# A change to a kernel

A Trainium2 kernel in raw Bass. Each change is traced through the code before it is run; then its result is given, and at the end why.

## The inputs

From the reference program:

~~~python
D_MODEL = 1024
BATCH = 1
SEQ = 256
DEPTH = 2
GLA_HEADS = 4
GLA_DK = 128
GLA_DV = 128
GLA_LOWRANK = 16
GLA_GATE_NORM = 16.0
GLA_CHUNK = 64
MOBA_HEADS = 8
MOBA_HD = 64
MOBA_BLOCK = 256
MOBA_TOPK = 3
MOBA_QCHUNK = 64
ROPE_THETA = 10000.0
MLSTM_HEADS = 4
MLSTM_DQK = 64
MLSTM_DV = 128
MLSTM_CHUNK = 64
MLSTM_CONV = 4
D_FF = 4 * D_MODEL
N_BRANCH = 3
EPS = 1e-6
GLA_K = GLA_HEADS * GLA_DK
GLA_V = GLA_HEADS * GLA_DV
MOBA_W = MOBA_HEADS * MOBA_HD
MLSTM_QK = MLSTM_HEADS * MLSTM_DQK
MLSTM_V = MLSTM_HEADS * MLSTM_DV
IN_SPLITS = (GLA_K, GLA_K, GLA_V, GLA_V, GLA_LOWRANK,
             MOBA_W, MOBA_W, MOBA_W,
             MLSTM_QK, MLSTM_QK, MLSTM_V, MLSTM_V, MLSTM_HEADS, MLSTM_HEADS,
             N_BRANCH * D_MODEL)
D_IN = sum(IN_SPLITS)
DEPTH_2 = 1
N_HEADS = 8
QK_NOPE_DIM = 64
QK_ROPE_DIM = 32
V_HEAD_DIM = 64
Q_LORA_RANK = 256
KV_LORA_RANK = 256
ATTN_WIDTH = N_HEADS * V_HEAD_DIM
Q_BLOCK = 128
FOURIER_GROUPS = 8
FOURIER_GROUP_DIM = 64
N_ADA = 6
def setup_inputs(seed=0):
    out = dict(first_inputs(seed))
    for name, value in second_inputs(seed + 1).items():
        if name != "x":
            out[name + "_2"] = value
    return out
def setup_inputs(seed=0):
    import zlib
    import numpy as np
    out = dict(_drawn_inputs(seed))
    spreads = {}
    factors = {'gla_a_b': 8.0,
     'gla_norm_g': 5.998,
     'moba_qn_g': 8.0,
     'moba_kn_g': 8.0,
     'mlstm_i_b': 8.0,
     'mlstm_norm_g': 6.968,
     'gate_b': 8.0,
     'b_ada_2': 6.652,
     'g_norm_mix_2': 8.0,
     'g_q_lat_2': 8.0,
     'g_kv_lat_2': 8.0,
     'w_uq_2': 8.0,
     'w_uk_2': 8.0,
     'b_gates_2': 8.0,
     'g_norm_ffn_2': 8.0,
     'b_router_group_2': 8.0,
     'b_router_expert_2': 8.0,
     'g_norm_final_2': 7.956,
     'b_ada_final_2': 2.842}
    for name, (base, spread) in spreads.items():
        noise = np.random.default_rng([zlib.crc32(name.encode()), seed]).standard_normal(out[name].shape)
        drawn = base * np.exp(spread * noise) if base else spread * noise
        out[name] = __import__('jax').numpy.asarray(drawn.astype(out[name].dtype))
    for name, factor in factors.items():
        out[name] = (out[name] * factor).astype(out[name].dtype)
    return out
~~~

## The kernel

This version passes the check below. Parts that the changes do not touch are left out, as marked.

~~~python
from contextlib import ExitStack
import numpy as np
import concourse.bass as bass
from concourse import mybir
F32 = mybir.dt.float32
F32R = mybir.dt.float32r
BF16 = mybir.dt.bfloat16
U8 = mybir.dt.uint8
I32 = mybir.dt.int32
ALU = mybir.AluOpType
ACT = mybir.ActivationFunctionType
AX_X = mybir.AxisListType.X
P = 128
T = 256
NT = T // P
D = 1024
KD = D // P
DEPTH = 2
L = 64
NC = T // L
W = 512
EPS = 1e-6
NEG = -1e30
FF_CHUNKS = 4 * D // W
# ... lines 25 to 36 left out
LAYER_UNITS = 16 * 2 + 6 + 4 + 4 * FF_CHUNKS
BLOCK2_UNITS = 12 + 2 + 4 + 4
DENSE_UNITS = DEPTH * LAYER_UNITS + BLOCK2_UNITS
UNITS = DENSE_UNITS + 3 * EXPERTS
DENSE_HALVES, HALVES = 2 * DENSE_UNITS, 2 * UNITS
HID_BASE = 2 * DEPTH * FF_CHUNKS
SORT_BASE = KD // 2 * (2 * DEPTH + 2)
# ... lines 44 to 60 left out
B2_AT, B2_N = offsets(B2_COLS)
CONST_AT, CONST_N = offsets(CONST_COLS)
MOE_AT, MOE_N = offsets(MOE_COLS)
LOW, HIGH, MID, SPARE = (4, 5), (0, 1), (2, 3), (6, 7)
PAIRED = [(4 * (g // 2) + g % 2, 4 * (g // 2) + g % 2 + 2) for g in range(H8 // 2)]
SIGNALS = """
dve act pool
hi lo used
landed0 landed1 landed2 landed3
ld_x ld_const ld_small ld_c ld_gate ld_rows ld_dft ld_ada0 ld_ada1 st_out
ones_set
rows_squared rows_mean rows_rsqrt row0_scaled row1_scaled
norm_turned norm_hi norm_lo
narrow_hi narrow_lo narrow_sum narrow_read narrow_turned
acc0 evac0 evac1 gate_sum gate_done
gla_up gla_abs gla_log gla_cum gla_exp gla_turned gla_scaled gla_kt gla_ke gla_at gla_masked
gla_kv gla_state gla_out gla_copied gla_var gla_rs gla_silu gla_y
rope_sq rope_var rope_scaled rope_done
moba_turned moba_qk
sm_score sm_max sm_exp sm_turned sm_copied sm_weighed sm_out
ml_set ml_turned ml_filled ml_conv ml_abs ml_log ml_w2 ml_iw ml_em ml_exp ml_spread ml_spread_read ml_cols
ml_kturned ml_kw ml_vx ml_kv ml_state ml_q ml_pick ml_gap ml_decay ml_score ml_weighed
ml_out ml_var ml_rs ml_o ml_y
br_turned br_hi br_lo br_prod br_sum
mix_turned mix_hi mix_lo x_sum
ff_relu ff_hid hid_turned hid_hi hid_lo
# ... lines 87 to 93 stand in the diff
ot_turned ot_copied y_hi y_lo
fin_row
""".split()
class Line:
    def __init__(self, e, sems, own):
        self.e, self.sems, self.own = e, sems, own
        self.told, self.passed, self.before = {}, {}, None
        self.half = 0
    def wait_ge(self, sem, value):
        if value > self.passed.get(sem, 0):
            self.e.wait_ge(self.sems[sem], value)
            self.passed[sem] = value
    def in_turn(self):
        if self.before:
            self.wait_ge(*self.before)
    def tell(self, ins, sem=None, chain=True):
        sem = sem or self.own
        ins.then_inc(self.sems[sem], 1)
        self.told[sem] = self.told.get(sem, 0) + 1
        if chain:
            self.before = (sem, self.told[sem])
class Pe(Line):
    def mm(self, out, lhsT, rhs, start=True, stop=True, sem=None):
        ins = self.e.matmul(out, lhsT, rhs, start=start, stop=stop, skip_group_check=True)
        if sem:
            ins.then_inc(self.sems[sem], 1)
    def turn(self, out, in_, ident, sem=None):
        ins = self.e.transpose(out, in_, ident)
        if sem:
            ins.then_inc(self.sems[sem], 1)
class Scalar(Line):
    def act(self, out, in_, func=ACT.Copy, sem=None, chain=True, **kw):
        if chain:
            self.in_turn()
        self.tell(self.e.activation(out, in_, func, **kw), sem, chain)
class Vector(Line):
    def tt(self, out, a, b, op, sem=None, chain=True):
        if chain:
            self.in_turn()
        self.tell(self.e.tensor_tensor(out, a, b, op), sem, chain)
    def ts(self, out, a, s1, s2, op0, op1=None, sem=None):
        self.in_turn()
        if op1 is None:
            self.tell(self.e.tensor_scalar(out, a, s1, None, op0), sem)
        else:
            self.tell(self.e.tensor_scalar(out, a, s1, s2, op0, op1), sem)
    def stt(self, out, a, s, b, op0, op1, sem=None):
        self.in_turn()
        self.tell(self.e.scalar_tensor_tensor(out=out, in0=a, scalar=s, in1=b, op0=op0, op1=op1), sem)
    def copy(self, out, a, sem=None):
        self.in_turn()
        self.tell(self.e.tensor_copy(out, a), sem)
    def reduce(self, out, a, op, sem=None, negate=None):
        self.in_turn()
        self.tell(self.e.tensor_reduce(out, a, AX_X, op, negate=negate), sem)
    def recip(self, out, a, sem=None):
        self.in_turn()
        self.tell(self.e.reciprocal(out, a), sem)
    def fill(self, out, v, sem=None):
        self.in_turn()
        self.tell(self.e.memset(out, v), sem)
    def scan(self, out, a, b, op0, op1, sem=None):
# ... lines 156 to 161 stand in the diff
CHUNKS = (0, 4, 1, 7, 5, 2, 8, 3, 6, 9) + tuple(range(10, 16))
PLACE = {c: n for n, c in enumerate(CHUNKS)}
CHUNK_HALVES = KD // 2
STREAM = CHUNK_HALVES * len(CHUNKS)
TURNS = (4, 5, 0)
def turn_banks(place):
    return tuple(TURNS[(NT * place + t) % 3] for t in range(NT))
def layer_order():
    order, step = [], [0]
    pieces = {n: CHUNK_HALVES for n in range(2)}
    def stream(n=1):
        for _ in range(n):
            if step[0] < STREAM:
                order.append("stream")
                step[0] += 1
                continue
            for b in pieces:
                if pieces[b]:
                    if f"turn{b}" in order:
                        order.append(f"branch{b}")
                        pieces[b] -= 1
                    break
    def made(c):
        return c is None or step[0] > CHUNK_HALVES * (PLACE[c] + 1)
    gla = [None] * 4 + [0] * 2 + [1] * 6 + [2] * 3 + [3] * 4
    mlstm = [7] * 11 + [8] * 4 + [9] * 8
# ... lines 188 to 205 left out
def block2_order():
    order, fill = [], ["stream"] * 16 + ["branch"] * 4
    order += ["stream"] * 4 + ["lat", "kr", "stream", "lat", "krturn", "stream", "stream", "latturn", "stream", "qkv"]
    for n in range(6):
        order += (["rot"] if n < 2 else []) + ["fourier", fill.pop(0)]
    for n in range(15):
        order.append("mla")
        if len(fill) > 1:
            order.append(fill.pop(0))
    return order + ["turn"] + fill + ["last"] * 3 + ["mix01", "last"]
ORDER2 = block2_order()
def build_program(nc, wall, wexp, moe, wada, small, gate_b, rows2, consts, dft, pos, c, x_in, out):
    with ExitStack() as ctx:
        def sb(name, shape, dt=F32):
            return ctx.enter_context(nc.sbuf_tensor(name, shape, dt))
# ... lines 221 to 223 left out
        X = sb("X", [P, NT, D])
# ... lines 225 to 234 left out
        cact = sb("cact", [P, KD])
# ... lines 236 to 238 left out
        g_at, G = nc.sbuf_base, sb("G", [P, NT, 3 * D])
        s_at, S = nc.sbuf_base, sb("S", [P, 5632])
        MS = sb("MS", [P, 2592])
        PS = ctx.enter_context(nc.psum_tensor("PS", [P, 8, W], F32))
        sems = {n: ctx.enter_context(nc.semaphore("s_" + n)) for n in SIGNALS}
        Gf = G[:, :, :].rearrange("p t n -> p (t n)")
        ada_rows = Gf[:, 0:4 * D].rearrange("p (c w) -> p c w", w=W)
# ... lines 246 to 266 left out
        xs = S[:, 0:NT * D].rearrange("p (t d) -> p t d", t=NT)
        mix = PR[:, 0:NT * D].rearrange("p (t d) -> p t d", t=NT)
        relu, hid = chunk(0), chunk(1)
        ada_stage, ada_acc = proj(4, 4), proj(8)[:, 0:W]
# ... lines 271 to 284 left out
        def sm_pt(n, g):
            a = S[:, 0:2 * W] if n < DEPTH else Gf[:, 4096:5120]
# ... lines 287 to 314 left out
        gates2 = PR[:, 0:NT * 2 * D].rearrange("p (t n) -> p t n", t=NT)
# ... lines 316 to 323 left out
        mix2 = PR[:, 6144:6144 + NT * D].rearrange("p (t d) -> p t d", t=NT)
# ... lines 325 to 327 left out
        before = MS[:, 1024 + MOE_AT["before"][0]:1024 + MOE_AT["before"][1]]
# ... lines 329 to 333 left out
        xs_hi = rounded("xs_hi", [P, NT, D], s_at, 2048)
        xs_lo = rounded("xs_lo", [P, NT, D], g_at, 4096)
# ... lines 336 to 343 left out
        def load_unit(e, u):
            e.dma_start(stage[:, u % STAGES, :], wall[u:u + 1, :, :].rearrange("o p n -> p (o n)")).then_inc(
                sems[f"landed{u % STAGES}"], 16)
# ... lines 347 to 415 left out
        def norm_dve(v, n):
            v.wait_ge("rows_squared", 2 * n + 2)
            v.ts(st[:, 2:4], st[:, 0:2], 1.0 / D, EPS, ALU.mult, ALU.add, sem="rows_mean")
# ... lines 419 to 425 left out
        def norm_gain_dve(v, n, i):
            v.wait_ge("rows_squared", 2 * n + 2)
            v.ts(st[:, 2:4], st[:, 0:2], 1.0 / D, EPS, ALU.mult, ALU.add, sem="rows_mean")
# ... lines 429 to 431 left out
            for t in range(NT):
                v.stt(xs[:, t, :], X[:, t, :], st[:, 2 + t:3 + t], gain, ALU.mult, ALU.mult, sem="row1_scaled" if t else "row0_scaled")
# ... lines 434 to 450 left out
        def raw_turn_dve(v, n, i, gain):
            for b in (2 * i, 2 * i + 1):
                v.wait_ge("norm_hi", 4 * n + b + 1)
                for k in (2 * b, 2 * b + 1):
                    v.stt(a_lo[:, k, :], PS[:, (SPARE + MID)[b], (k % 2) * T:(k % 2 + 1) * T], gain[:, k:k + 1],
                          r32(a_hi[:, k, :]), ALU.mult, ALU.subtract, sem="norm_lo" if k % 2 else None)
        def mean_dve(v, n):
            v.wait_ge("rows_squared", 2 * n + 2)
            v.ts(st[:, 2:4], st[:, 0:2], 1.0 / D, EPS, ALU.mult, ALU.add, sem="rows_mean")
        def diagonal_dve(v):
            mean_dve(v, 2 * DEPTH)
            v.wait_ge("rows_rsqrt", 2 * DEPTH + 1)
            for t in range(NT):
                v.ts(diag[:, t, :], ident, row_scale(t), None, ALU.mult, sem="row1_scaled" if t else "row0_scaled")
        def diagonal_pe(p):
            p.wait_ge("rows_added", FF_CHUNKS)
# ... lines 467 to 473 left out
        def diagonal_turn_act(a):
            n, shift = 2 * DEPTH, cond[:, 0:8]
# ... lines 476 to 480 left out
        def diagonal_turn_dve(v):
            n, shift = 2 * DEPTH, cond[:, 0:8]
            for b in range(KD // 2):
                v.wait_ge("norm_hi", 4 * n + b + 1)
                for k in (2 * b, 2 * b + 1):
                    v.stt(a_lo[:, k, :], PS[:, (SPARE + MID)[b], (k % 2) * T:(k % 2 + 1) * T], shift[:, k:k + 1],
# ... lines 487 to 491 left out
        def norm_turn_pe(p, n):
            p.wait_ge("ld_const", 16)
            p.wait_ge("row0_scaled", n - 2 * DEPTH + 1)
            p.wait_ge("row1_scaled", n - 2 * DEPTH + 1)
# ... lines 496 to 510 left out
        def norm_turn_dve(v, n, scale, bias=None):
            for b in range(KD // 2):
                v.wait_ge("norm_hi", 4 * n + b + 1)
                for k in (2 * b, 2 * b + 1):
                    ps = PS[:, b, (k % 2) * T:(k % 2 + 1) * T]
                    if bias is None:
                        v.stt(a_lo[:, k, :], ps, scale[:, k:k + 1], r32(a_hi[:, k, :]), ALU.mult, ALU.subtract,
                              sem="norm_lo" if k % 2 else None)
                    else:
                        v.stt(a_lo[:, k, :], ps, bias[:, k:k + 1], r32(a_hi[:, k, :]), ALU.add, ALU.subtract,
# ... lines 521 to 527 left out
        def narrow_groups(use):
            if use < DEPTH:
                return lay("wsm").rearrange("p (k n) -> p k n", k=KD), ((0, 16, 0), (16, MH, 32), (20, MH, 64)), 64 + MH
            name, n = (("wkr", ROPE2), ("wr", 36))[use - DEPTH]
            return b2(name).rearrange("p (k n) -> p k n", k=KD), ((0, n, 0),), n
        def narrow_weights_act(a, use, later=0):
            src, groups, width = narrow_groups(use)
            hi, lo = narrow_views(width)
            a.wait_ge("ld_small", 16 * (min(use, DEPTH) + 1))
# ... lines 537 to 541 left out
            for x, n, row in groups:
                a.act(hi[:, :, row:row + n], src[:, :, x:x + n], sem="narrow_hi" if x + n in (24, ROPE2, 36) else None)
        def narrow_weights_dve(v, use):
            src, groups, width = narrow_groups(use)
            hi, lo = narrow_views(width)
            v.wait_ge("narrow_hi", use + 1)
            for x, n, row in groups:
                v.tt(lo[:, :, row:row + n], src[:, :, x:x + n], r32(hi[:, :, row:row + n]), ALU.subtract,
                     sem="narrow_lo" if x + n in (24, ROPE2, 36) else None)
        def narrow_pe(p, use, norm):
# ... lines 552 to 557 left out
            if use < DEPTH:
# ... lines 559 to 573 left out
        def narrow_tokens_dve(v, use):
            n = narrow_groups(use)[2]
            v.wait_ge("narrow_sum", use + 1)
            v.copy(MS[0:n, 0:T], PS[0:n, 6, 0:T], sem="narrow_read")
            v.wait_ge("narrow_turned", use - DEPTH + 1)
        def sums0(l, n):
            return (16 + 6 + FF_CHUNKS + 1) * l + n
# ... lines 581 to 610 left out
        def stream_dve(v, l):
            for n in range(16):
                banks = turn_banks(n)
                for half in range(CHUNK_HALVES):
# ... lines 615 to 618 left out
                    elif half == CHUNK_HALVES - 1:
# ... lines 620 to 627 left out
                        v.stt(G[:, 0, cols], PS[:, banks[0], :], row_scale(0), G[:, 1, cols], ALU.mult, ALU.add, sem="gate_sum")
                        v.wait_ge("used", v.half + 1)
                        v.stt(G[:, 1, cols], PS[:, banks[1], :], row_scale(1), G[:, 1, cols], ALU.mult, ALU.add, sem="gate_sum")
# ... lines 631 to 635 left out
        def gla_pe(p, l):
# ... lines 637 to 642 left out
            for src in range(2):
                evac_done(p, l, src)
                for b in range(2):
                    if src == 0:
# ... lines 647 to 649 left out
                    for j in range(2):
                        for t in range(NT):
                            p.turn(PS[:, 6 + b, (2 * j + t) * P:(2 * j + t + 1) * P],
                                   chunk(src)[:, t, (2 * b + j) * P:(2 * b + j + 1) * P], ident,
# ... lines 654 to 719 left out
        def gla_dve(v, l):
# ... lines 721 to 723 left out
            v.stt(gE1, gB, -1.0, gB, ALU.mult, ALU.max, sem="gla_abs")
# ... lines 725 to 727 left out
            v.stt(gB, gB, 0.0, gE1, ALU.min, ALU.subtract)
# ... lines 729 to 734 left out
            for src in range(2):
                v.wait_ge("gla_exp", 2 * l + src + 1)
                for b in range(2):
                    v.wait_ge("gla_turned", 4 * l + 2 * src + b + 1)
                    cols = slice(b * W, (b + 1) * W)
                    ps = PS[:, 6 + b, :]
                    if src == 0:
                        v.stt(gE1[:, cols], ps, float(GD) ** -0.5, gE1[:, cols], ALU.mult, ALU.mult, sem="gla_scaled")
# ... lines 743 to 747 left out
            v.fill(gB, 0.0)
            yield
            for t in range(NT):
                v.wait_ge("gla_at", 2 * l + t + 1)
                v.in_turn()
                v.tell(v.e.copy_predicated(heads(gat[:, t, :], GH), gm8[:, :].unsqueeze(1).broadcast_to([P, GH, P]),
                                           heads(PS[:, 6 + t, :], GH)), "gla_masked")
                yield
            for cix in range(NC - 1):
                v.wait_ge("gla_kv", 3 * l + cix + 1)
                bank = 6 + cix % 2
                if cix == 0:
                    v.copy(gS[0], PS[:, bank, :], sem="gla_state")
                else:
                    for h in range(GH):
                        hc = slice(h * P, (h + 1) * P)
                        v.stt(gS[cix][:, hc], gS[cix - 1][:, hc], gdec[:, h * NC + cix:h * NC + cix + 1], PS[:, bank, hc],
# ... lines 765 to 767 left out
            for t in range(NT):
                v.wait_ge("gla_out", 2 * l + t + 1)
                v.copy(gout, PS[:, 6 + t, :], sem="gla_copied")
# ... lines 771 to 891 left out
        def softmax_dve(v, n, dst, scale, causal, score):
# ... lines 893 to 899 left out
            for t in range(NT):
# ... lines 901 to 904 left out
                for g in range(4):
# ... lines 906 to 909 left out
                    if causal:
                        v.wait_ge("sm_turned", at + g - 1)
                        cm = const("cmask")[:, T - keys:T].unsqueeze(1).broadcast_to([P, 2, keys])
                        v.stt(pv, ps, scale, cm, ALU.mult, ALU.add)
# ... lines 914 to 1059 left out
        def mlstm_dve(v, l):
            yield
            v.wait_ge("ml_filled", 2 * l + 2)
            for g in range(4):
                v.ts(qk[:, g, :], pad[:, g, 0:T], conv[:, g, 0:1], None, ALU.mult)
                for j in range(1, 4):
                    v.stt(qk[:, g, :], pad[:, g, j:j + T], conv[:, g, j:j + 1], qk[:, g, :], ALU.mult, ALU.add,
# ... lines 1067 to 1074 left out
            v.stt(mtmp, b_, -1.0, b_, ALU.mult, ALU.max, sem="ml_abs")
            yield
            v.wait_ge("ml_log", l + 1)
            v.stt(mtmp, b_, 0.0, mtmp, ALU.min, ALU.subtract)
# ... lines 1079 to 1084 left out
            v.fill(st[0:MH, 120:121], 0.0)
            v.copy(bl.unsqueeze(2), c4(b_)[:, :, L - 1:L])
# ... lines 1087 to 1093 left out
            v.copy(iwa[:, T:T + 4], st[0:MH, 132:136], sem="ml_iw")
# ... lines 1095 to 1099 left out
            v.copy(st[:, 144:168], PS[:, MID[0], 0:24])
# ... lines 1101 to 1104 left out
            v.fill(vx[:, :, :, MV:MV + 1], 1.0, sem="ml_set")
# ... lines 1106 to 1109 left out
            for cix in range(NC - 1):
                v.wait_ge("ml_kv", 3 * l + cix + 1)
                bank = MID[cix % 2]
                if cix == 0:
                    v.copy(mS[0].rearrange("p g v -> p (g v)"), PS[:, bank, 0:258], sem="ml_state")
                else:
                    for pr in range(2):
                        v.stt(mS[cix][:, pr, :], mS[cix - 1][:, pr, :], iwb[:, pr, T + cix:T + cix + 1],
                              PS[:, bank, pr * 129:(pr + 1) * 129], ALU.mult, ALU.add, sem="ml_state" if pr else None)
                yield
            for t in range(NT):
                v.wait_ge("ml_pick", 2 * l + t + 1)
                v.tt(dm, ml_cols[:, 0, t, :].unsqueeze(2).broadcast_to([P, MH, P]), heads(PS[:, MID[0], :], MH), ALU.subtract)
                v.stt(dm, dm, 0.0, const("lmask").unsqueeze(1).broadcast_to([P, MH, P]), ALU.min, ALU.add, sem="ml_gap")
# ... lines 1124 to 1133 left out
                v.copy(den.rearrange("p (j b o) -> p j b o", j=2, o=1), o2[:, :, :, MV:MV + 1])
                v.stt(den, den, -1.0, den, ALU.mult, ALU.max)
# ... lines 1136 to 1157 left out
        def turn_rows_pe(p, i, src, banks):
            for b in range(2):
                for j in range(2):
                    for t in range(NT):
                        k = 2 * b + j
                        p.turn(PS[:, banks[b], (2 * j + t) * P:(2 * j + t + 1) * P], src[:, t, k * P:(k + 1) * P], ident,
# ... lines 1164 to 1184 left out
        def branch_dve(v, b, first, acc, gate, gates_done, banks, sums):
            v.wait_ge("gate_done", gates_done)
            for nh in range(2):
# ... lines 1188 to 1190 left out
                gs = [gate[:, t, b * D + nh * W:b * D + (nh + 1) * W] for t in range(NT)]
# ... lines 1192 to 1197 left out
                if not first:
                    for t in range(NT):
                        v.tt(acc[:, t, cols], acc[:, t, cols], gs[t], ALU.add, sem="br_sum" if t else None)
                spent_dve(v)
                yield
        def mix_turn_pe(p, src, half, sums):
            p.wait_ge("br_sum", sums)
            for b in (2 * half, 2 * half + 1):
                for j in range(2):
                    for t in range(NT):
                        k = 2 * b + j
                        p.turn(PS[:, (MID + SPARE)[b], (2 * j + t) * P:(2 * j + t + 1) * P], src[:, t, k * P:(k + 1) * P], ident,
# ... lines 1210 to 1219 left out
        def mix_pe(p, n, src, sums, pairs, last=()):
            for half in range(2):
                for nh in range(2):
                    if nh and not half:
                        mix_turn_pe(p, src, 1, sums)
# ... lines 1225 to 1270 left out
        def down_pe(p, nk, hi, lo, first, final):
            accs = [[PS[:, 2 * t, :], PS[:, 2 * t + 1, :]] for t in range(NT)]
            for k in range(nk):
                half_ready(p)
                if not (final and k == nk - 1):
                    product(p, accs, hi, lo, k, [(0, W), (W, D)], first and k == 0, False, True)
# ... lines 1277 to 1298 left out
                a.wait_ge("hid_turned", 2 * i + b + 1)
                a.act(hi[:, 2 * b:2 * b + 2, :].rearrange("p k t -> p (k t)"), PS[:, SPARE[b], :], sem="hid_hi")
        def hid_turn_dve(v, i):
            hi, lo = hid_cols(i)
            for b in range(2):
                v.wait_ge("hid_hi", 2 * i + b + 1)
                v.tt(lo[:, 2 * b:2 * b + 2, :].rearrange("p k t -> p (k t)"), PS[:, SPARE[b], :],
                     r32(hi[:, 2 * b:2 * b + 2, :].rearrange("p k t -> p (k t)")), ALU.subtract, sem="hid_lo")
        def hid_ready(p, i):
            p.wait_ge("hid_hi", 2 * (i + 1))
            p.wait_ge("hid_lo", 2 * (i + 1))
        def ada_pe(p, j):
            p.wait_ge("ada_sum", j + 1)
            if j < FF_CHUNKS:
                for i in range(4):
                    p.mm(PS[:, 6, i:i + 1], ada_acc[:, i * P:(i + 1) * P], ones[:, 0:1], sem="ada_spread" if i == 3 else None)
            else:
                p.mm(PS[:, 7, :], ones[:, :], ada_acc, sem="ada_spread")
        def ada_act(a, j):
            if j < FF_CHUNKS:
                a.wait_ge("ada_spread", j + 1)
                a.act(ada_cols[:, 4 * j:4 * j + 4], PS[:, 6, 0:4], sem="ada_read")
        def ada_dve(v, j):
            v.wait_ge("act", 1)
            for k in range(KD):
                src = ada_stage[:, k * W:(k + 1) * W]
# ... lines 1325 to 1331 stand in the diff
                if k % 2:
                    yield
        def ada_rows_dve(v, j):
# ... lines 1335 to 1342 stand in the diff
                p.wait_ge("ada_read", min(i, FF_CHUNKS))
                p.wait_ge("rows_added", i - FF_CHUNKS)
                hid_turn_pe(p, i)
            for cl in range(FF_CHUNKS):
                i = FF_CHUNKS * l + cl
                if cl + 1 < FF_CHUNKS:
                    up_pe(p, None, 2 * i + 2, lambda: turn(i))
                hid_ready(p, i)
                if i + 1 == 2 * FF_CHUNKS:
                    p.wait_ge("ff_relu", 2 * i + 2)
                    gain_rows_pe(p, 8, LOW)
                for k, _ in enumerate(down_pe(p, 4, *hid_cols(i), cl == 0, cl == FF_CHUNKS - 1)):
                    if k == 1:
                        ada_pe(p, i)
                    if k == 2 and cl + 2 == FF_CHUNKS:
                        turn(i + 1)
        def ff_act(a, l):
            def hidden(i):
                for t in range(NT):
                    if t == 0:
                        a.wait_ge("acc0", sums0(l, 22 + i - FF_CHUNKS * l + 1))
                    else:
                        a.wait_ge("used", a.half + 1)
                    a.wait_ge("ff_hid", 2 * i)
                    a.wait_ge("rows_rsqrt", 2 * l + 2)
                    a.act(relu[:, t, :], PS[:, (LOW if i % FF_CHUNKS else HIGH)[t], :], ACT.Relu, scale=row_scale(t), sem="ff_relu")
            spent_act(a)
            raw_turn_act(a, 2 * l + 1, 1, lay("g2"))
            a.wait_ge("norm_lo", 8 * l + 8)
            a.in_turn()
# ... lines 1373 to 1380 stand in the diff
            spent_act(a)
            for cl in range(FF_CHUNKS):
                i = FF_CHUNKS * l + cl
                if cl + 1 < FF_CHUNKS:
                    spent_act(a, 2)
                    hid_turn_act(a, i)
                    spent_act(a)
                    hidden(i + 1)
                    spent_act(a)
                spent_act(a, 2)
                ada_act(a, i)
                spent_act(a)
                if cl + 2 == FF_CHUNKS:
                    hid_turn_act(a, i + 1)
                spent_act(a)
                if l + 1 == DEPTH and cl == 3:
                    for k in range(2):
                        a.wait_ge("ang_set", k + 1)
                        a.act(rope2[:, k, :], Gf[:, 5312 + 32 * k:5344 + 32 * k], ACT.Sin, sem="ang_sin")
        def ff_dve(v, l):
            def hidden(i):
                for t in range(NT):
                    v.wait_ge("ff_relu", 2 * i + t + 1)
                    v.wait_ge("hid_turned", 2 * i)
                    v.tt(hid[:, t, :], relu[:, t, :], relu[:, t, :], ALU.mult, sem="ff_hid")
            spent_dve(v)
# ... lines 1407 to 1409 left out
            hidden(FF_CHUNKS * l)
            spent_dve(v)
            for cl in range(FF_CHUNKS):
                i = FF_CHUNKS * l + cl
                ada = ada_dve(v, i)
                if cl + 1 < FF_CHUNKS:
# ... lines 1416 to 1420 left out
                        spent_dve(v)
                        next(ada, None)
                else:
                    whole(ada)
                spent_dve(v, 2)
                ada_rows_dve(v, i)
                spent_dve(v)
                if cl + 2 == FF_CHUNKS:
                    hid_turn_dve(v, i + 1)
                if cl + 1 < FF_CHUNKS:
                    spent_dve(v)
                if l + 1 == DEPTH and cl == 1:
                    cond_dve(v)
                if l + 1 == DEPTH and cl == 2:
                    angles_dve(v)
            for n in range(2):
                if n == 0:
                    v.wait_ge("acc0", sums0(l + 1, 0))
                else:
                    v.wait_ge("used", v.half + 1)
                for t in range(NT):
                    cols = slice(n * W, (n + 1) * W)
                    v.tt(X[:, t, cols], PS[:, 2 * t + n, :], X[:, t, cols], ALU.add, sem="x_sum")
                if l + 1 == DEPTH:
                    v.wait_ge("gain_rows", 1)
                    for t in range(NT):
# ... lines 1447 to 1452 stand in the diff
                    g.wait_ge("x_sum", 8 * l + 4)
                g.wait_ge("ada_sum", j)
                for u in range(2):
                    g.e.dma_start(ada_stage[:, u * UNIT:(u + 1) * UNIT],
                                  wada[2 * j + u:2 * j + u + 1, :, :].rearrange("o p n -> p (o n)")).then_inc(
                        sems[f"ld_ada{u}"], 16)
        OPERANDS = ((0, 3, ga_hi, ga_lo, SPARE), (2, 9, h_hi, h_lo, MID), (1, 4, at_hi, at_lo, SPARE))
        MIX_PAIRS = (HIGH, LOW)
        def branch_banks(n):
            return [turn_banks(16 + 2 * n + nh) for nh in range(2)]
        def layer_pe(p, l):
            p.wait_ge("ld_const", 16)
            for i in range(2):
                raw_turn_pe(p, 2 * l, i, (("ada_read", FF_CHUNKS * l), ("x_sum", 8 * l - 2 + 2 * i)) if l else (("ld_x", 16),))
            bank_free = {}
            parts = dict(stream=stream_pe(p, l, bank_free), gla=gla_pe(p, l), moba=moba_pe(p, l), mlstm=mlstm_pe(p, l))
            for n, (_, _, hi, lo, _) in enumerate(OPERANDS):
                def ready(j, n=n):
                    return (("br_hi", 6 * l + 2 * n + j + 1), ("br_lo", 6 * l + 2 * n + j + 1))
                parts[f"branch{n}"] = branch_pe(p, hi, lo, ready, bank_free, branch_banks(n), 6 * l + 2 * n)
            turn_after = ((("gla_y", 2 * l + 2), ("moba_qk", 4 * l + 4)), (("ml_y", 2 * l + 2),), (("sm_out", 2 * l + 2),))
            for name in ORDER:
                if name in parts:
                    next(parts[name], None)
                elif name == "narrow":
                    narrow_pe(p, l, 2 * l)
                elif name.startswith("turn"):
# ... lines 1480 to 1483 left out
                elif name == "mix01":
# ... lines 1485 to 1488 left out
        def layer_act(a, l):
# ... lines 1490 to 1499 left out
            a.e.dma_start(G[:, 1, :], gate_b[l:l + 1, :].broadcast_to([P, 3 * D])).then_inc(sems["ld_gate"], 16)
            narrow_weights_act(a, l)
            parts = dict(stream=stream_act(a, l), gla=gla_act(a, l), moba=moba_act(a, l), mlstm=mlstm_act(a, l))
            for name in ORDER:
                if name in parts:
                    next(parts[name], None)
                elif name.startswith("turn"):
                    n = int(name[4:])
                    turn_rows_act(a, 3 * l + n, OPERANDS[n][2], OPERANDS[n][4])
                elif name.startswith("branch"):
                    spent_act(a)
                elif name == "mix01":
# ... lines 1512 to 1514 left out
        def layer_dve(v, l):
# ... lines 1516 to 1522 left out
            narrow_weights_dve(v, l)
            parts = dict(stream=stream_dve(v, l), gla=gla_dve(v, l), rope=rope_dve(v, l), moba=moba_dve(v, l),
                         mlstm=mlstm_dve(v, l))
            for n, (b, _, _, _, _) in enumerate(OPERANDS):
                parts[f"branch{n}"] = branch_dve(v, b, n == 0, mix, G, 12 * l + 12, branch_banks(n), sums0(l, 16 + 2 * n))
            for name in ORDER:
                if name in parts:
                    next(parts[name], None)
                elif name == "narrow":
                    v.wait_ge("narrow_sum", l + 1)
                    scales = MS[0:64 + MH, 0:T]
                    v.copy(scales, PS[0:64 + MH, 7, 0:T])
                    v.tt(fix[0:16, 0:T], PS[0:16, 6, 0:T], scales[0:16, :], ALU.mult)
                    v.tt(lf_row, PS[64:64 + MH, 6, 0:T], scales[64:64 + MH, :], ALU.mult)
                    v.tt(li_row, PS[32:32 + MH, 6, 0:T], scales[32:32 + MH, :], ALU.mult, sem="narrow_read")
                    v.fill(pad[:, :, 0:3], 0.0, sem="ml_set")
                    v.ts(conv[:, 2:4, :], conv[:, 2:4, :], float(MK) ** -0.5, None, ALU.mult)
                elif name.startswith("turn"):
                    n = int(name[4:])
                    turn_rows_dve(v, 3 * l + n, OPERANDS[n][2], OPERANDS[n][3], OPERANDS[n][4])
                elif name == "mix01":
                    mix_turn_dve(v, l, 0)
            mix_dve(v, l, MIX_PAIRS, None, None, [lambda: raw_turn_dve(v, 2 * l + 1, 0, lay("g2"))])
            ff_dve(v, l)
        def layer_pool(g, l):
            norm_pool(g, 2 * l)
            parts = dict(gla=gla_pool(g, l), rope=rope_pool(g, l), mlstm=mlstm_pool(g, l))
            for name in ORDER:
                if name in parts:
                    next(parts[name], None)
            norm_pool(g, 2 * l + 1)
            ff_pool(g, l)
        def gate_cols(i):
            return slice(GATES2[i] * W, (GATES2[i] + 1) * W)
        def stream2_pe(p, bank_free):
            for n in range(6):
                banks = turn_banks(n)
                for half in range(CHUNK_HALVES):
                    norm_ready(p, 2 * DEPTH, 2 * half)
                    project_half(p, banks, 2 * half, KD, free=((), ()) if half else [bank_free.get(b, ()) for b in banks],
                                 tell0=half == CHUNK_HALVES - 1)
                    if half == CHUNK_HALVES - 1:
                        for t, b in enumerate(banks):
                            bank_free[b] = ((f"evac{t}", 20 + n + 1) if n < 2 else ("gate_sum", 24 + 2 * (n - 2) + t + 1),)
                    yield
        def stream2_act(a):
            def gate(i):
                for t in range(NT):
                    a.wait_ge("gate_sum", 24 + 2 * i + t + 1)
                    a.act(gates2[:, t, gate_cols(i)], gates2[:, t, gate_cols(i)], ACT.Sigmoid, sem="gate_done")
            for n in range(6):
                for half in range(CHUNK_HALVES):
                    if half == CHUNK_HALVES - 1 and n < 2:
                        a.wait_ge("acc0", sums0(DEPTH, n + 1))
                        a.act(chunk(4 + n)[:, 0, :], PS[:, turn_banks(n)[0], :], sem="evac0")
                    if half == 1 and n > 2:
                        gate(n - 3)
                    spent_act(a)
                    if half == CHUNK_HALVES - 1 and n == 5:
                        gate(3)
                    yield
        def stream2_dve(v):
            for n in range(6):
                banks = turn_banks(n)
                for half in range(CHUNK_HALVES):
                    if half == CHUNK_HALVES - 1 and n < 2:
                        v.wait_ge("used", v.half + 1)
                        v.copy(chunk(4 + n)[:, 1, :], PS[:, banks[1], :], sem="evac1")
                    elif half == CHUNK_HALVES - 1:
                        cols = gate_cols(n - 2)
                        v.wait_ge("ld_gate", 48)
                        for t in range(NT):
                            if t == 0:
                                v.wait_ge("acc0", sums0(DEPTH, n + 1))
# ... lines 1597 to 1651 left out
        def latents_dve(v):
            gains = lsm[:, B2_AT["gq"][0]:B2_AT["gkv"][1]]
            for b in range(2):
                v.wait_ge("lat_hi", b + 1)
                for k in (2 * b, 2 * b + 1):
                    v.stt(h_lo[:, k, :], PS[:, MID[b], (k % 2) * T:(k % 2 + 1) * T], gains[:, k:k + 1], r32(h_hi[:, k, :]),
# ... lines 1658 to 1669 left out
        def angles_dve(v):
            pf, ang, n, r = (Gf[:, 5120 + 64 * i:5120 + 64 * (i + 1)] for i in range(4))
# ... lines 1672 to 1678 left out
            v.copy(pf[:, 0:NT], posi)
            for t in range(NT):
                v.ts(ang[:, t * 16:(t + 1) * 16], const("invf"), pf[:, t:t + 1], None, ALU.mult)
            for i, (quarter, shift) in enumerate(((0.25, np.pi / 2), (0.0, 0.0))):
# ... lines 1683 to 1686 left out
                v.stt(rr, nn, -c1, a, ALU.mult, ALU.add)
                v.stt(rr, nn, -c2, rr, ALU.mult, ALU.add)
                v.stt(rr, nn, -c3, rr, ALU.mult, ALU.add)
                v.ts(rr, rr, float(shift), lim, ALU.add, ALU.min)
                v.ts(rr, rr, -lim, None, ALU.max, sem="ang_set")
        def cond_dve(v):
            v.wait_ge("ld_small", 16 * (DEPTH + 1))
            v.wait_ge("ada_read", FF_CHUNKS)
# ... lines 1695 to 1724 left out
        def qkv_dve(v):
            for half, banks in enumerate(QKV):
                width, dst, view = qkv_parts(half)
                v.wait_ge("used", v.half + 1)
                v.copy(dst(1), view(PS[:, banks[1], 0:width]), sem="evac1")
                spent_dve(v)
        def mla_pe(p):
            p.wait_ge("mla_rot", 2)
            p.wait_ge("lat_lo", 4)
            for i, src in enumerate((Q, K)):
                for g in range(4):
# ... lines 1736 to 1738 left out
                    for j in range(2):
                        for t in range(NT):
                            h = 2 * g + j
                            p.turn(PS[0:QK2, bank, (2 * j + t) * P:(2 * j + t + 1) * P], src[:, t, h * QK2:(h + 1) * QK2], ident,
# ... lines 1743 to 1746 left out
            yield from softmax_pe(p, DEPTH, lambda h, t: QT[:, h, tok(t)], lambda h, n: KT[:, h, 0:n],
                                  lambda h, t: V[:, t, h * HD:(h + 1) * HD], False, MID)
        def mla_act(a):
# ... lines 1750 to 1755 left out
            yield from softmax_act(a, DEPTH, float(QK2) ** -0.5, False, MID)
        def rotate_dve(v, x, n, cs, sem=None):
            cos, sin = (a.unsqueeze(1).broadcast_to([P, n, 16]) for a in cs)
            w4 = [Gf[:, 5376 + 128 * i:5376 + 128 * i + 16 * n].rearrange("p (n d) -> p n d", n=n) for i in range(4)]
# ... lines 1760 to 1766 left out
        def rotation_dve(v):
            v.wait_ge("ang_sin", 2)
            v.wait_ge("evac0", 26)
            for t in range(NT):
# ... lines 1771 to 1773 left out
                v.copy(heads(K[:, t, :], H8)[:, :, HD:QK2], kr[:, t:t + 1, :].broadcast_to([P, H8, 32]), sem="mla_rot")
                yield
        def mla_dve(v):
            v.wait_ge("fou_feat", 2)
            for i, dst in enumerate((QT, KT)):
                for g in (0, 2):
                    v.wait_ge("mla_turned", 4 * i + g + 1)
                    v.copy(dst[:, 2 * g:2 * g + 2, :], PS[0:QK2, (MID + SPARE)[g], :].rearrange("p (h t) -> p h t", h=2),
                           sem="mla_t0")
                yield
            yield from softmax_dve(v, DEPTH, lambda t: chunk(4)[:, t, :], float(QK2) ** -0.5, False, MID)
# ... lines 1785 to 1790 left out
        def first_max(v, x, n, best, onehot, sem=None):
# ... lines 1792 to 1800 left out
        def order_dve(v):
# ... lines 1802 to 1805 left out
            v.stt(key, PS[:, 7, 256:260], 4.0, const("desc")[:, 0:4], ALU.mult, ALU.add)
            v.copy(rank[:, 0, :], PS[:, 7, 264:268])
            v.copy(rank[:, 1, :], PS[:, 7, 272:276])
# ... lines 1809 to 1813 left out
            v.copy(order_at, cnt[0:1, :], sem="order_set")
            v.ts(base, pos, 0.0, float(P), ALU.is_gt, ALU.mult)
            v.stt(base, pos, float(P), base, ALU.mult, ALU.add)
# ... lines 1817 to 1821 left out
        def weights_dve(v):
# ... lines 1823 to 1831 left out
            for t in range(NT):
                v.stt(sel[:, t, :], oh1[:, t, :], NEG, sel[:, t, :], ALU.mult, ALU.add)
# ... lines 1834 to 1880 left out
        def sort_first_dve(v, b):
            v.wait_ge("norm_hi", SORT_BASE + b + 1)
            for k in (2 * b, 2 * b + 1):
                v.stt(a_lo[:, k, :], PS[:, b, (k % 2) * T:(k % 2 + 1) * T], cond[:, 16 + k:17 + k], r32(a_hi[:, k, :]),
# ... lines 1885 to 1889 left out
        def sort_rest_dve(v, k):
            v.wait_ge("norm_hi", SORT_BASE + 5 + k)
            v.stt(sorted_rest[:, :, 1, k, :], PS[:, 7, 0:3 * P].rearrange("p (x s) -> p x s", x=3),
# ... lines 1893 to 1928 left out
        def expert_down_pe(p, i):
# ... lines 1930 to 1936 left out
            for k in range(2):
                half_ready(p)
                expert_product(p, tiles, accs, k, [(0, W), (W, D)], i % PER_GROUP == 0 and k == 0,
# ... lines 1940 to 1947 left out
        def experts_pe(p):
# ... lines 1949 to 1956 left out
            for i in range(EXPERTS):
# ... lines 1958 to 1960 left out
                elif i < KD + TILES:
# ... lines 1962 to 1976 left out
        def experts_act(a):
# ... lines 1978 to 1985 left out
            a.e.dma_start(PR[:, 8192:8192 + D], rows2[0:1, 4 * D:5 * D].broadcast_to([P, D])).then_inc(sems["ld_rows"], 16)
# ... lines 1987 to 1995 left out
            for i in range(EXPERTS):
# ... lines 1997 to 2001 left out
                elif i < KD + TILES:
# ... lines 2003 to 2013 left out
        def experts_dve(v):
            def hidden(i):
                for t, x in enumerate(group_of(i)):
                    v.wait_ge("ex_silu", hidden_before(i) + t + 1)
                    v.wait_ge("hid_turned", HID_BASE + i)
                    v.stt(eh[:, t, :], sg[:, t, :], cws[:, x, i % PER_GROUP:i % PER_GROUP + 1], PS[:, up_bank(i, t), F:2 * F],
# ... lines 2020 to 2033 left out
            v.copy(cws, PS[:, 7, 256:256 + 8 * TILES].rearrange("p (x e) -> p x e", x=TILES), sem="cw_read")
# ... lines 2035 to 2053 left out
            for t in range(NT):
                for n in range(2):
                    cols = slice(n * W, (n + 1) * W)
                    v.wait_ge("gat_done", 4 + KD + 2 * t + n + 1)
                    v.tt(MS[:, 0:W], PS[:, 4 + 2 * t + n, :], ada_rows[:, 2 + n, :], ALU.mult)
# ... lines 2059 to 2061 left out
        def block2_pe(p):
            diagonal_pe(p)
            bank_free = {}
            parts = dict(stream=stream2_pe(p, bank_free), fourier=fourier_pe(p), mla=mla_pe(p),
                         branch=branch_pe(p, h_hi, h_lo, lambda j: (("lat_hi", 3 + j), ("lat_lo", 3 + j)), bank_free,
                                          last_banks(0), 6 * DEPTH),
                         last=branch_pe(p, at_hi, at_lo, lambda j: (("br_hi", 13 + j), ("br_lo", 13 + j)), bank_free,
                                        last_banks(1), 6 * DEPTH + 2))
            for name in ORDER2:
                if name in parts:
                    next(parts[name], None)
                elif name == "kr":
                    narrow_pe(p, 2, 2 * DEPTH)
                elif name == "krturn":
                    narrow_turn_pe(p, 2)
                elif name == "latturn":
                    latents_pe(p)
                elif name == "qkv":
                    qkv_pe(p)
                elif name == "turn":
                    p.wait_ge("sm_out", 6)
                    turn_rows_pe(p, 6, chunk(4), MID)
                elif name == "mix01":
# ... lines 2085 to 2089 left out
        def block2_act(a):
            a.e.dma_start(gates2[:, 1, :], rows2[0:1, 5 * D:7 * D].broadcast_to([P, 2 * D])).then_inc(sems["ld_gate"], 16)
            norm_act(a, 4, "x_sum", (15, 16), False, MS[:, 0:1024].unsqueeze(1).broadcast_to([P, NT, D]))
            a.e.dma_start(dftc, dft).then_inc(sems["ld_dft"], 16)
            a.e.dma_start(MS[:, 1024:1024 + MOE_N], moe).then_inc(sems["ld_dft"], 16)
# ... lines 2095 to 2097 left out
            for name in ORDER2:
                if name in parts:
                    next(parts[name], None)
                elif name == "latturn":
                    latents_act(a)
                elif name == "qkv":
                    qkv_act(a)
                elif name == "turn":
                    turn_rows_act(a, 6, at_hi, MID)
                elif name in ("branch", "last"):
                    spent_act(a)
                elif name == "mix01":
# ... lines 2110 to 2115 left out
            for t in range(NT):
                a.wait_ge("fin_row", t + 1)
                a.e.dma_start(out[t * P:(t + 1) * P, :], xs[:, t, :]).then_inc(sems["st_out"], 16)
        def block2_dve(v):
# ... lines 2120 to 2122 left out
            parts = dict(stream=stream2_dve(v), lat=latent_norm_dve(v), fourier=fourier_dve(v), rot=rotation_dve(v),
                         mla=mla_dve(v),
                         branch=branch_dve(v, 1, True, mix2, gates2, 28, last_banks(0), sums0(DEPTH, 6)),
                         last=branch_dve(v, 0, False, mix2, gates2, 32, last_banks(1), sums0(DEPTH, 8)))
            for name in ORDER2:
                if name in parts:
                    next(parts[name], None)
                elif name == "kr":
                    v.wait_ge("narrow_sum", 3)
                    v.copy(MS[0:ROPE2, 0:T], PS[0:ROPE2, 6, 0:T], sem="narrow_read")
                elif name == "krturn":
                    v.wait_ge("narrow_turned", 1)
                    v.copy(kr, narrow_out(2), sem="rope_kr")
                elif name == "latturn":
                    latents_dve(v)
                elif name == "qkv":
                    qkv_dve(v)
                elif name == "turn":
                    turn_rows_dve(v, 6, at_hi, at_lo, MID)
                elif name == "mix01":
                    mix_turn_dve(v, 2, 0)
            mix_dve(v, 2, MIX_PAIRS, ada_rows[:, 0:2, :], narrow_weights_dve)
# ... lines 2145 to 2148 left out
            gain = PR[:, 8192:8192 + D]
            scf, shf = (ada_rows[:, i:i + 2, :].rearrange("p c w -> p (c w)") for i in (6, 4))
            v.ts(scf, scf, 1.0, None, ALU.add)
            v.wait_ge("ld_rows", 32)
# ... lines 2153 to 2166 left out
        def _(e):
            sp = Line(e, sems, None)
            sp.wait_ge("ld_x", 16)
            for u in range(DENSE_UNITS):
# ... lines 2171 to 2173 left out
                e.dma_start(stage[:, u % STAGES, :], wall[u:u + 1, :, :].rearrange("o p n -> p (o n)")).then_inc(
                    sems[f"landed{u % STAGES}"], 16)
# ... lines 2176 to 2178 left out
            for u, (i, part) in enumerate(EXPERT_PARTS, DENSE_UNITS):
# ... lines 2180 to 2182 left out
                e.dma_start(stage[:, u % STAGES, :], wexp[bass.ds(groups[i // PER_GROUP], 1), n:n + 1, :, :].rearrange(
                    "g o p n -> p (g o n)")).then_inc(sems[f"landed{u % STAGES}"], 16)
            sp.wait_ge("st_out", 16 * NT)
        @block.scalar
        def _(e):
            a = Scalar(e, sems, "act")
            e.dma_start(X[:, :, :], x_in.rearrange("(t p) d -> p t d", p=P)).then_inc(sems["ld_x"], 16)
            e.dma_start(csm[:, :], consts).then_inc(sems["ld_const"], 16)
            e.dma_start(lsm[:, :], small[0:1, :, :].rearrange("o p n -> p (o n)")).then_inc(sems["ld_small"], 16)
            e.dma_start(cact[:, :], c).then_inc(sems["ld_c"], 16)
            a.wait_ge("ld_c", 16)
            a.act(cact[:, :], cact[:, :], ACT.Silu)
            for l in range(DEPTH):
# ... lines 2196 to 2198 left out
        def _(e):
            v = Vector(e, sems, "dve")
            v.fill(ones[:, :], 1.0)
            v.fill(mhalf[:, :], -0.5, sem="ones_set")
            v.wait_ge("ld_const", 16)
            v.ts(gm8[:, :], const("lmask"), 0.0, None, ALU.is_equal)
            for l in range(DEPTH):
# ... lines 2206 to 2208 left out
        def _(e):
            g = Gp(e, sems, "pool")
            for l in range(DEPTH):
# ... lines 2212 to 2214 left out
        def _(e):
            p = Pe(e, sems, None)
            for l in range(DEPTH):
# ... lines 2218 to 2258 left out
def _mix(w):
    a, b = _chunk(w[:, 0:W]), _chunk(w[:, W:D])
    return [a[0:1], b[0:1], a[1:2], b[1:2]]
def _layout(i):
# ... lines 2263 to 2265 left out
    for l in range(DEPTH):
# ... lines 2267 to 2271 left out
        for c in range(FF_CHUNKS):
            if c + 1 < FF_CHUNKS:
# ... lines 2274 to 2296 left out
    for l in range(DEPTH):
# ... lines 2298 to 2307 left out
    six = [b_ada[k * D:(k + 1) * D] for k in range(6)]
    parts = dict(gmix=_cols(i["g_norm_mix_2"][0]), gffn=_cols(i["g_norm_ffn_2"][0]), gq=_cols(i["g_q_lat_2"][0]),
# ... lines 2310 to 2312 left out
                 wr=_narrow(np.concatenate([i["w_router_group_2"][0], i["w_router_expert_2"][0].reshape(D, 32)], 1)),
# ... lines 2314 to 2317 left out
    rows2 = np.concatenate([six[2], six[5], bf[:D], bf[D:], i["g_norm_final_2"], i["b_gates_2"][0]])[None]
    wa, wf = i["w_ada_2"][0], i["w_ada_final_2"]
    order = [wa[:, k * D:(k + 1) * D] for k in (0, 1, 3, 4, 2, 5)] + [wf[:, :D], wf[:, D:]]
    wada = np.concatenate([_chunk(w[:, n:n + W]) for w in order for n in (0, W)], 0)
    consts, dft = _constants()
    return dict(wall=wall, wexp=wexp, moe=moe, wada=wada, small=np.stack(layers), gate_b=i["gate_b"],
                rows2=rows2, consts=consts, dft=dft,
                pos=i["positions_2"].reshape(NT, P).T, c=_cols(i["c_2"].reshape(-1)), x_in=i["x"][0])
def kernel(**inputs):
# ... lines 2327 to 2333 left out
    out = nc.dram_tensor("out", (T, D), F32, kind="ExternalOutput").ap()
    build_program(nc, out=out, **args)
    result = run_bass_kernel_spmd(nc, [arrays], core_ids=[0])
    return result.results[0]["out"].reshape(1, T, D)
~~~

## The check

Each version is built for the chip and then run in the instruction-level simulator with its race detector on. The run must end, and the outputs must be finite and agree with the reference within bounds. A version can fail by a data race, a semaphore race, a deadlock, NaN or inf, wrong values, a read of memory that it has not written, or a refusal by the build. The simulator fills memory that was never written with NaN and refuses most reads of bytes that still belong to an earlier tile. The race detector takes semaphore waits and drains, with what follows from them, as order. Queue order serves between TensorE's matmuls and transposes, except in the row-tile case below; on another engine it does not order a compute instruction's write after an earlier compute instruction's read, whatever the distance. It also counts as data races, when nothing orders them, two engines on one PSUM bank and 32-partition quadrant, reads included; two matmuls from different row tiles of one tiling mode into one bank and quadrant; and two Pool instructions in which different Q7 cores both read or both write the same 16 partitions, the cores being counted from each operand's start partition. A wait on an engine's compute instruction covers its earlier compute instructions. Most reads of SBUF or PSUM bytes last written under another tensor's name are refused, padding included.

## Change 1, to the kernel above

~~~diff
--- before.py
+++ after.py
@@ -87,7 +87,7 @@
 ada_sum ada_spread ada_read
 cond_set rope_kr fou_seq fou_read fou_feat
 lat_var lat_rs lat_normed ang_set ang_sin lat_turned lat_hi lat_lo mla_rot mla_turned mla_t0 mla_t1
-rows_added
+rows_zeroed rows_added
 route_sub route_exp
 ex_silu ex_hid
 gain_rows grp_onehot grp_counted order_set vs_hi vs_lo slot_set gat_done cw_set cw_sum cw_read
@@ -156,6 +156,9 @@
         self.in_turn()
         self.tell(self.e.tensor_tensor_scan(out, a, b, 0.0, op0, op1), sem)
 class Gp(Line):
+    def fill(self, out, v, sem=None):
+        self.in_turn()
+        self.tell(self.e.memset(out, v), sem)
     def tt(self, out, a, b, op, sem=None):
         self.in_turn()
         self.tell(self.e.tensor_tensor(out, a, b, op), sem)
@@ -1325,7 +1328,10 @@
                 if k == 0:
                     v.wait_ge("ada_spread", j)
                 v.wait_ge(f"ld_ada{k // 4}", 16 * (j + 1))
-                if k == 0:
+                if k == 0 and j >= FF_CHUNKS:
+                    v.wait_ge("ld_rows", 16)
+                    v.stt(ada_acc, src, cact[:, 0:1], ada_rows[:, j - FF_CHUNKS, :], ALU.mult, ALU.add)
+                elif k == 0:
                     v.ts(ada_acc, src, cact[:, 0:1], None, ALU.mult)
                 else:
                     v.stt(ada_acc, src, cact[:, k:k + 1], ada_acc, ALU.mult, ALU.add, sem="ada_sum" if k == KD - 1 else None)
@@ -1335,8 +1341,7 @@
             if j >= FF_CHUNKS:
                 row = ada_rows[:, j - FF_CHUNKS, :]
                 v.wait_ge("ada_spread", j + 1)
-                v.wait_ge("ld_rows", 16)
-                v.tt(row, PS[:, 7, :], row, ALU.add, sem="rows_added")
+                v.copy(row, PS[:, 7, :], sem="rows_added")
         def ff_pe(p, l):
             up_pe(p, 2 * l + 1, 0)
             def turn(i):
@@ -1373,8 +1378,6 @@
             a.e.dma_start(lsm[:, :], small[l + 1:l + 2, :, :].rearrange("o p n -> p (o n)")).then_inc(sems["ld_small"], 16)
             if l + 1 == DEPTH:
                 a.e.dma_start(posi, pos).then_inc(sems["ld_c"], 16)
-                a.wait_ge("br_sum", 4 * DEPTH)
-                a.e.dma_start(Gf[:, 0:4 * D], rows2[0:1, 0:4 * D].broadcast_to([P, 4 * D])).then_inc(sems["ld_rows"], 16)
             norm_act(a, 2 * l + 1, "x_sum", (8 * l + 3, 8 * l + 4), False)
             spent_act(a, 2)
             hidden(FF_CHUNKS * l)
@@ -1447,6 +1450,9 @@
                         v.tt(xs[:, t, n * W:(n + 1) * W], X[:, t, n * W:(n + 1) * W], PS[:, LOW[n], :], ALU.mult)
             spent_dve(v)
         def ff_pool(g, l):
+            if l + 1 == DEPTH:
+                g.wait_ge("br_sum", 4 * DEPTH)
+                g.fill(Gf[:, 0:4 * D], 0.0, sem="rows_zeroed")
             for cl in range(FF_CHUNKS):
                 j = FF_CHUNKS * l + cl
                 if cl == 0:
~~~

### Trace

Step 1. The hunks, in the diff's order.
- SIGNALS: the new semaphore `rows_zeroed` is added before `rows_added`.
- `Gp.fill`: a new Pool memset helper that tells a semaphore.
- `ada_dve`: for j >= FF_CHUNKS the k = 0 step becomes `v.wait_ge("ld_rows", 16)` and an `stt` that reads `ada_rows[:, j - FF_CHUNKS, :]` and writes `ada_acc`.
- `ada_rows_dve`: the `ld_rows` wait goes, and the PSUM bank 7 add becomes `v.copy(row, PS[:, 7, :], sem="rows_added")`.
- `ff_act`: the wait on `br_sum` and the DMA of `rows2[0:1, 0:4 * D]` into `Gf[:, 0:4 * D]`, with its `ld_rows` increment of 16, go.
- `ff_pool`: on the last layer it waits `br_sum` 8 and fills `Gf[:, 0:4 * D]` with 0.0, telling `rows_zeroed`.

Step 2. SIGNALS and `rows_zeroed`. It is incremented once, by `g.fill(Gf[:, 0:4 * D], 0.0, sem="rows_zeroed")`. The name is new, so only lines added by the diff could wait on it under that name. No added line does. `Line.in_turn` could wait for it on Pool itself through `self.before`, but no other engine does. An unused semaphore is harmless in itself; whether the missing waiter matters depends on who reads and writes `Gf` after the fill, taken up in steps 9 and 10.

Step 3. `Gp.fill`. It calls `self.e.memset(out, v)` on `nc.gpsimd`, with an SBUF output. The Trainium skill's GPSIMD page lists memset among that engine's common operations and forbids only PSUM. `Gf` is SBUF, `[P, 4096]` fp32 within 2 * 3 * 1024 = 6144 columns. The operand is legal and in bounds.

Step 4. `ada_dve`, operands first. FF_CHUNKS = 4 * 1024 // 512 = 8. With DEPTH = 2, j = i runs 0..7 in layer 0 and 8..15 in layer 1. For j = 0..7 the old `v.ts` path is taken, so layer 0 is unchanged. For j = 8, `ada_rows[:, 0, :]` is `[P, 512]`; for j = 12, row 4; for j = 15, row 7. There are 4096 / 512 = 8 rows, so all indices fit. `src`, `cact[:, 0:1]` and the row all lie in SBUF from partition 0, so the `stt` shape is legal.

Step 5. Who meets `v.wait_ge("ld_rows", 16)` at j = 8? In the version before, the printed increments of `ld_rows` were two: the DMA in `ff_act`, and `a.e.dma_start(PR[:, 8192:8192 + D], rows2[0:1, 4 * D:5 * D]...)` in `experts_act`. The printed waits agree with two: 16 for the first, and `v.wait_ge("ld_rows", 32)` in `block2_dve` for both. The diff removes the first and adds no other DMA. So the only printed source of 16 is now the one in `experts_act`, on the ACT queue.

Can ACT reach it while DVE stands at j = 8? Before the experts, ACT runs `block2_act`, whose early call is `norm_act(a, 4, "x_sum", (15, 16), False, ...)`. `x_sum` is told by DVE; the last four of layer 1 come from the loop `for n in range(2)` at the end of `ff_dve`, after all eight trips of `cl`. Trip cl = 0 of layer 1 creates `ada = ada_dve(v, 8)`, and the code then advances it in that trip; the lines 1416 to 1420 are left out, but `next(ada, None)` is printed, and every later trip and `whole(ada)` run the same k = 0 wait. So DVE must pass `ld_rows` 16 before `x_sum` reaches 13, and ACT needs `x_sum` 15 and 16 before the `experts_act` DMA. The two wait on each other.

Step 6. Could another engine release the cycle? PE in `ff_pe` calls `ada_pe(p, i)` at k == 1 of the down projection, which waits `ada_sum` j + 1 = 9. `ada_sum` is told only at k = KD - 1 of `ada_dve` for j = 8, after the blocked wait. PE therefore stops at i = 8 too. Pool in `ff_pool` waits `g.wait_ge("ada_sum", j)`: j = 8 needs 8, which layer 0 supplied, so it issues the loads for j = 8 and then stops at j = 9. SP issues weights until its stages are unspent. None of these touches `ld_rows`. Even on the assumption that the first wait were passed by the later DMA, the total would be 16, and `v.wait_ge("ld_rows", 32)` would still have no supplier. A hidden further increment of `ld_rows` would not fit with 16 and 32 as the printed values of the passing code.

Step 7. `ada_rows_dve`. `v.copy(row, PS[:, 7, :], sem="rows_added")` follows `v.wait_ge("ada_spread", j + 1)`, so PE's write of bank 7 precedes it, as before. The `rows_added` count is still one per j >= 8, which matches `p.wait_ge("rows_added", FF_CHUNKS)` in `diagonal_pe`. At j = 8 it is not reached.

Step 8. `ff_act`. The removed `a.wait_ge("br_sum", 4 * DEPTH)` guarded only the removed DMA, as far as the printed lines go; `norm_act` with `x_sum` 8l + 3 comes next and is a later event on DVE. Removing the wait leaves no printed access uncovered.

Step 9. `ff_pool`: does the fill hit live data? `br_sum` is told in `branch_dve` only when `not first`, with two trips of `nh` and two such branches: 4 a layer, so 8 after layer 1's last branch. By then DVE has finished its reads of the gates in `G`, and DVE had waited `gate_done` for ACT's sigmoids. The fill is closed against earlier accesses by that wait.

Against the later one it is not: the `stt` of step 4 reads `ada_rows` after `ld_rows` and `ld_ada0`, neither of which reports the memset. The weight DMA is issued after the fill on the Pool queue, but the Trainium skill's GPSIMD page says completion gates only what waits on the instruction's semaphore. That would be an unordered pair, but DVE never gets to issue the read.

Step 10. The values, had the run gone on. After the fill nothing printed writes the bias (`six[2], six[5], bf`) into `Gf`; the sum through `ones` would carry zeros in its place, and `b_ada_2` scaled by 6.652 would be missing. This too lies behind the blocked wait.

Step 11. Weighing. The hang at `ld_rows` 16 in `ada_dve` for j = 8 holds on every schedule: DVE waits on a DMA that ACT issues only after DVE's own later `x_sum`. The race between the Pool fill and the `stt`, and the lost bias, come after it and are not met. The forecast is that the run stops in layer 1's feed-forward part with DVE on `ld_rows`, PE on `ada_sum` 9, and ACT and Pool behind them. The left-out lines could alter this only by holding another `ld_rows` increment, which the printed counts speak against.

Verdict before the run: it deadlocks (chance of passing: 2 in 100).

### Result

The version deadlocked.

~~~text
DeadlockException: Deadlock detected!
simulate(): machine quiescent with 7 timeline(s) still parked — deadlock:
  Core 0: PE waits for DVE, DVE waits for ACT, ACT waits for PE.
  Core 0: PE is stuck at I-12405 (EventSemaphore, just before kernel.py:117): s_hid_lo (Sem213) is 16 and must be >= 18. DVE I-5959 (TensorTensor, kernel.py:133) would add 1, but comes 7 instructions after I-5947, where DVE is stuck; 47 more instructions would add to it.
  Core 0: DVE is stuck at I-5947 (EventSemaphore, just before kernel.py:142): s_ld_rows (Sem115) is 0 and must be >= 16. ACT I-3216 (DMACopy, kernel.py:1992) would add 16, but comes 352 instructions after I-2662, where ACT is stuck.
  Core 0: ACT is stuck at I-2662 (Activation, kernel.py:128): s_used (Sem105) is 240 and must be >= 241. PE I-12417 (Matmult, kernel.py:117) would add 1, but comes 12 instructions after I-12405, where PE is stuck; 291 more instructions would add to it.
  Core 0: SP is stuck at I-431 (DMACopy, kernel.py:2180): s_lo (Sem104) is 241 and must be >= 242. DVE I-5952 (TensorTensor, kernel.py:133) would add 1, but comes 3 instructions after I-5947, where DVE is stuck; 290 more instructions would add to it.
  Core 0: PL is stuck at I-7921 (DMACopy, kernel.py:1462): s_ada_sum (Sem214) is 8 and must be >= 9. DVE I-5982 (TensorScalarPtr, kernel.py:142) would add 1, but comes 20 instructions after I-5947, where DVE is stuck; 7 more instructions would add to it.
~~~

## Trying a fix

Step 5 found this: `s_ld_rows` is 0 against DVE's 16, and its only supplier is ACT's I-3216. Step 10 names the lost bias. The repair must load it after `rows_zeroed`, into one partition, because `ones` sums all 128; ACT can do this after `hidden`.

~~~diff
--- before.py
+++ after.py
@@ -1382,4 +1382,7 @@
             spent_act(a, 2)
             hidden(FF_CHUNKS * l)
+            if l + 1 == DEPTH:
+                a.wait_ge("rows_zeroed", 1)
+                a.e.dma_start(Gf[0:1, 0:4 * D], rows2[0:1, 0:4 * D]).then_inc(sems["ld_rows"], 16)
             spent_act(a)
             for cl in range(FF_CHUNKS):
~~~

The load follows the fill through `rows_zeroed`, and DVE's wait for 16 covers both; 32 is restored for `block2_dve`. `hidden` already waits for `rows_rsqrt` 4, likely told in `norm_pool` just before the fill, and DVE needs its `ff_relu` before j = 8, so no cycle should form. One biased partition gives the bias once. The remaining risk is a left-out use of `Gf` by another engine, which looks small. Chance of passing: 88 in 100.

The patched version passed the check.

The run confirms that the cycle is gone and the outputs agree with the reference; the patched version was not run on a chip. The patch cures the fault and keeps the zeroed rows, the seeded sum and the plain copy. The load now stands after `norm_act` and the first `hidden` in ACT's code; before the change it stood ahead of them. "likely told in `norm_pool`" is a guess at left-out lines.

## Why change 1 failed

The rule that decides the case is in the code and the message: a wait needs its increment from an instruction that does not itself depend on that wait. Before the change, the DMA deleted from `ff_act` supplied the first 16 of `ld_rows` without needing any DVE wait on it to have passed. The debugging page of the Trainium skill names unsatisfiable semaphore waits as a cause of hangs, so a chip would hang too; not run.

The trace in hindsight. The verdict of the trace was right. Step 5 decided it, by counting the printed increments of `ld_rows` and placing the remaining one behind DVE's own later work; its path through the left-out lines 1416 to 1420 is borne out by the message.

Step 6 is false in "PE therefore stops at i = 8 too", as placed at `ada_sum` 9: `hid_ready(p, 8)` comes before `down_pe`, and PE is stuck there, on `s_hid_lo`. Step 11 repeats it in "PE on `ada_sum` 9".

The unordered pair of step 9 and the lost bias of step 10 were not met: Pool is past the fill, but DVE never reaches the `stt` that would read it. The patched version has neither: ACT waits for `rows_zeroed` before the DMA, DVE waits for that DMA, and the DMA brings the bias.

To carry over. When a change removes an instruction that increments a semaphore, or moves or adds a wait on one, check for each wait that enough of the remaining increments to reach its count come from instructions that do not depend on that wait.
